# A change to a kernel

A Trainium2 kernel in Tile for eight cores. Each change is traced through the code before it is run; then its result is given, and at the end why.

## The reference

~~~python
import jax, jax.numpy as jnp
from jax import lax
import numpy as np
D_MODEL = 2048
BATCH = 1
SEQ = 256
DEPTH = 2
HEAD_DIM = 128
N_HEADS = D_MODEL // HEAD_DIM
N_SB_HEADS = N_HEADS // 2
N_FOX_HEADS = N_HEADS - N_SB_HEADS
Q_BLOCK = 128
POOL_WINDOWS = (2, 4, 8, 16)
N_POOL_GROUPS = len(POOL_WINDOWS)
POOL_GROUP = D_MODEL // N_POOL_GROUPS
D_FF = ((int(8 * D_MODEL / 3) + 255) // 256) * 256
CONV_WIDTH = 3
N_MOD = 6
EPS = 1e-6
N_ATTN_LAYERS = (DEPTH + 1) // 2
N_POOL_LAYERS = DEPTH // 2
kernel_name = "stickbreak_fox_pool_convffn_adaln"
def rms_norm(x, gain):
    xf = x.astype(jnp.float32)
    y = xf * lax.rsqrt(jnp.mean(xf * xf, axis=-1, keepdims=True) + EPS)
    return (y * gain.astype(jnp.float32)).astype(x.dtype)
def modulate(h, shift, scale):
    return h * (1.0 + scale[:, None, :]) + shift[:, None, :]
def attention_mixer(h, w_in, b_forget, w_out):
    B, S, D = h.shape
    proj = h @ w_in
    qkv = proj[..., :3 * D].reshape(B, S, 3, N_HEADS, HEAD_DIM)
    q = qkv[:, :, 0].transpose(0, 2, 1, 3)
    k = qkv[:, :, 1].transpose(0, 2, 1, 3)
    v = qkv[:, :, 2].transpose(0, 2, 1, 3)
    f_logit = proj[..., 3 * D:].astype(jnp.float32) + b_forget.astype(jnp.float32)
    F = jnp.cumsum(jax.nn.log_sigmoid(f_logit), axis=1).transpose(0, 2, 1)
    nb = S // Q_BLOCK
    q_blocks = q.reshape(B, N_HEADS, nb, Q_BLOCK, HEAD_DIM).transpose(2, 0, 1, 3, 4)
    F_blocks = F.reshape(B, N_FOX_HEADS, nb, Q_BLOCK).transpose(2, 0, 1, 3)
    starts = jnp.arange(nb, dtype=jnp.int32) * Q_BLOCK
    s_idx = jnp.arange(S)
    v_sb, v_fx = v[:, :N_SB_HEADS], v[:, N_SB_HEADS:]
    scale = HEAD_DIM ** -0.5
    def block(args):
        qb, Fq, start = args
        t_idx = start + jnp.arange(Q_BLOCK)
        z = jnp.einsum('bhqd,bhkd->bhqk', qb, k).astype(jnp.float32) * scale
        z_sb, z_fx = z[:, :N_SB_HEADS], z[:, N_SB_HEADS:]
        strict = s_idx[None, :] < t_idx[:, None]
        log_rest = jnp.where(strict, jax.nn.log_sigmoid(-z_sb), 0.0)
        log_after = lax.cumsum(log_rest, axis=3, reverse=True) - log_rest
        w_sb = jnp.where(strict, jnp.exp(jax.nn.log_sigmoid(z_sb) + log_after), 0.0)
        o_sb = jnp.einsum('bhqk,bhkd->bhqd', w_sb.astype(v.dtype), v_sb)
        causal = s_idx[None, :] <= t_idx[:, None]
        logits = z_fx + Fq[..., :, None] - F[:, :, None, :]
        p = jax.nn.softmax(jnp.where(causal, logits, -jnp.inf), axis=-1)
        o_fx = jnp.einsum('bhqk,bhkd->bhqd', p.astype(v.dtype), v_fx)
        return jnp.concatenate([o_sb, o_fx], axis=1)
    out = lax.map(block, (q_blocks, F_blocks, starts))
    out = out.transpose(1, 0, 3, 2, 4).reshape(B, S, D)
    return out @ w_out
def pool_mixer(h, w_pool, pool_scale):
    B, S, D = h.shape
    hf = h.astype(jnp.float32).reshape(B, S, N_POOL_GROUPS, POOL_GROUP)
    cs = jnp.cumsum(hf, axis=1)
    pos = jnp.arange(S)
    diffs = []
    for g, w in enumerate(POOL_WINDOWS):
        c_g = cs[:, :, g]
        lagged = jnp.pad(c_g, ((0, 0), (w, 0), (0, 0)))[:, :S]
        count = jnp.minimum(pos + 1, w).astype(jnp.float32)[None, :, None]
        diffs.append((c_g - lagged) / count - hf[:, :, g])
    d = jnp.stack(diffs, axis=2).astype(h.dtype)
    y = jnp.einsum('bsgc,gce->bsge', d, w_pool).reshape(B, S, D)
    return y * pool_scale
def conv_ffn(h, w_up, conv_w, conv_b, w_down):
    S = h.shape[1]
    u = h @ w_up
    up = jnp.pad(u, ((0, 0), (CONV_WIDTH - 1, 0), (0, 0)))
    y = conv_b
    for i in range(CONV_WIDTH):
        y = y + up[:, i:i + S] * conv_w[i]
    a, g = jnp.split(y, 2, axis=-1)
    return (jax.nn.silu(g) * a) @ w_down
def setup_float32(seed: int = 0) -> dict:
    key = jax.random.key(0)
    ks = jax.random.split(key, 16)
    n = jax.random.normal
    D, F2 = D_MODEL, 2 * D_FF
    return {
        "x": n(ks[0], (BATCH, SEQ, D), jnp.float32),
        "c": n(ks[1], (BATCH, D), jnp.float32),
        "w_mod": n(ks[2], (DEPTH, D, N_MOD * D), jnp.float32) * (0.5 * D ** -0.5),
        "b_mod": n(ks[3], (DEPTH, N_MOD * D), jnp.float32) * 0.02,
        "norm_gain": 1.0 + 0.1 * n(ks[4], (DEPTH, 2, D), jnp.float32),
        "w_attn_in": n(ks[5], (N_ATTN_LAYERS, D, 3 * D + N_FOX_HEADS), jnp.float32) * D ** -0.5,
        "b_forget": jax.random.uniform(ks[6], (N_ATTN_LAYERS, N_FOX_HEADS), jnp.float32, 1.0, 4.0),
        "w_attn_out": n(ks[7], (N_ATTN_LAYERS, D, D), jnp.float32) * D ** -0.5,
        "w_pool": n(ks[8], (N_POOL_LAYERS, N_POOL_GROUPS, POOL_GROUP, POOL_GROUP), jnp.float32) * POOL_GROUP ** -0.5,
        "pool_scale": 1.0 + 0.1 * n(ks[9], (N_POOL_LAYERS, D), jnp.float32),
        "w_up": n(ks[10], (DEPTH, D, F2), jnp.float32) * D ** -0.5,
        "conv_w": n(ks[11], (DEPTH, CONV_WIDTH, F2), jnp.float32) * CONV_WIDTH ** -0.5,
        "conv_b": n(ks[12], (DEPTH, F2), jnp.float32) * 0.02,
        "w_down": n(ks[13], (DEPTH, D_FF, D), jnp.float32) * D_FF ** -0.5,
        "final_gain": 1.0 + 0.1 * n(ks[14], (D,), jnp.float32),
    }
def reference_float32(x, c, w_mod, b_mod, norm_gain, w_attn_in, b_forget, w_attn_out, w_pool, pool_scale,
              w_up, conv_w, conv_b, w_down, final_gain):
    cond = jax.nn.silu(c)
    for l in range(DEPTH):
        mod = cond @ w_mod[l] + b_mod[l]
        sh1, sc1, g1, sh2, sc2, g2 = jnp.split(mod, N_MOD, axis=-1)
        h = modulate(rms_norm(x, norm_gain[l, 0]), sh1, sc1)
        i = l // 2
        if l % 2 == 0:
            y = attention_mixer(h, w_attn_in[i], b_forget[i], w_attn_out[i])
        else:
            y = pool_mixer(h, w_pool[i], pool_scale[i])
        x = x + g1[:, None, :] * y
        h = modulate(rms_norm(x, norm_gain[l, 1]), sh2, sc2)
        x = x + g2[:, None, :] * conv_ffn(h, w_up[l], conv_w[l], conv_b[l], w_down[l])
    return rms_norm(x, final_gain)
_drawn_inputs = setup_float32
def setup_float32(seed=0):
    import zlib
    import numpy as np
    out = dict(_drawn_inputs(seed))
    spreads = {}
    factors = {'conv_b': 7.199}
    for name, (base, spread) in spreads.items():
        noise = np.random.default_rng([zlib.crc32(name.encode()), seed]).standard_normal(out[name].shape)
        drawn = base * np.exp(spread * noise) if base else spread * noise
        out[name] = __import__('jax').numpy.asarray(drawn.astype(out[name].dtype))
    for name, factor in factors.items():
        out[name] = (out[name] * factor).astype(out[name].dtype)
    return out
def setup_inputs():
    return {k: jnp.asarray(v).astype(jnp.bfloat16) for k, v in setup_float32(0).items()}
def reference(**inputs):
    out = reference_float32(**{k: v.astype(jnp.float32) for k, v in inputs.items()})
    return jax.tree.map(lambda v: v.astype(jnp.bfloat16), out)
~~~

## The kernel

This version passes the check below. Parts that the changes do not touch are left out, as marked.

~~~python
import ml_dtypes
import numpy as np
from concourse import bass, mybir
F32 = mybir.dt.float32
BF = mybir.dt.bfloat16
ACT = mybir.ActivationFunctionType
OP = mybir.AluOpType
AX = mybir.AxisListType
GROUPS = [list(range(8))]
D = 2048
KT = 16
FF = 5632
HID = 704
C0 = 384
C1 = HID - C0
EPS = 1e-6
NEG = -1e30
DEPTH_IN_FLIGHT = 3
WM = 6
UP_ORDER = ((0, 1, 2, 5, 3, 4), (5, 0, 1, 2, 3, 4))
def input_shard_spec():
    eight = ("core_a", "core_b", "hbm")
    return {
        "x": (None, None, eight),
        "w_attn_out": (None, None, eight),
        "w_pool": (None, ("core_a", "core_b"), None, "hbm"),
        "w_down": (None, eight, None),
    }
def _tables():
# ... lines 30 to 40 left out
    for r in range(8):
# ... lines 42 to 46 left out
        band[r, :, 2] = ((lag + 128 >= 0) & (lag + 128 < w)).astype(np.float32)
        stick = 1.0 if r < 4 else 0.0
        per[r, :, 0] = 1.0 - stick
        per[r, :, 1] = 0.0 if r < 4 else NEG
        per[r, :, 2 + r // 2] = 1.0
        per[r, :, 8:264] = 1.0 / np.minimum(t + 1, w)
        per[r, :, 264:] = upper
        for h in range(2):
            sel[r, 2 * (r % 4) + h, h * 128 : h * 128 + 128] = 1.0
    return common.astype(bf), per, band.astype(bf), sel
def kernel(tc, ins, outs):
    nc = tc.nc
# ... lines 59 to 65 left out
    ):
# ... lines 67 to 69 left out
        t_band = nc.inline_tensor(band_np, "t_band")
        t_sel = nc.inline_tensor(sel_np, "t_sel")
        nc.scalar.preload_act_table_set("natural_log_exp_and_others")
        pid = nc.sync.partition_id()
        pid_a = nc.scalar.partition_id()
        pid_g = nc.gpsimd.partition_id()
        def ps(tag, dt=F32):
            tag = {"dn": "ms"}.get(tag, tag)
            bufs = 4
            return psm.tile([128, 512 if dt == F32 else 1024], dt, tag=tag, bufs=bufs, name=f"ps_{tag}")
        bulk = []
        def load(dst, src, behind=None):
            ins_ = nc.sync.dma_start(out=dst, in_=src)
            if behind is not None:
                tc.add_manual_dep(
# ... lines 85 to 88 left out
                )
            bulk.append(ins_)
            if len(bulk) > DEPTH_IN_FLIGHT:
                tc.add_manual_dep(
# ... lines 93 to 96 left out
                )
            return ins_
        w_mod = [ins["w_mod"][l].rearrange("(k p) c -> p k c", p=128) for l in range(2)]
        def load_mod(l, j):
            parts = []
            for q in range(2):
                w = wts.tile([128, 8, 256], BF, tag="wm", bufs=WM, name="wm")[:]
                load(w, w_mod[l][:, q * 8 : q * 8 + 8, bass.ds(pid * 256 + j * D, 256)])
                parts.append(w)
            return parts
        x_tok = cst.tile([128, 2, 256], BF, name="x_tok")
        nc.scalar.dma_start(out=x_tok[:], in_=ins["x"][0].rearrange("(b p) c -> p b c", p=128))
        common = cst.tile([128, 3, 128], BF, name="common")
        nc.scalar.dma_start(out=common[:], in_=t_common[:])
        c_rows = cst.tile([16, 128], BF, name="c_rows")
        nc.scalar.dma_start(out=c_rows[:], in_=ins["c"][0, :].rearrange("(k p) -> k p", p=128))
        vec_rows = cst.tile([16, 256], BF, name="vec_rows")
        late_rows = cst.tile([2, 256], BF, name="late_rows")
# ... lines 115 to 126 left out
        mean_w = cst.tile([128, 1], BF, name="mean_w")
        nc.vector.memset(mean_w[:], 1.0 / D)
        ones8 = cst.tile([8, 128], F32, name="ones8")
        nc.vector.memset(ones8[:], 1.0)
        neg_ones = cst.tile([128, 128], F32, name="neg_ones")
        nc.vector.memset(neg_ones[:], -1.0)
        eps_t = cst.tile([128, 1], F32, name="eps_t")
        nc.vector.memset(eps_t[:], EPS)
        one_t = cst.tile([128, 1], F32, name="one_t")
        nc.vector.memset(one_t[:], 1.0)
        class Block:
            def __init__(self, bufs):
                self.cm = tc.collective(replica_groups=GROUPS, shared_outs=[b[:] for b in bufs], sems=len(bufs))
                self.cc = self.cm.__enter__()
                self.bufs = bufs
                self.n = 0
            def send(self, dst, src, **pattern):
                recv = self.cc.sems[self.n]
                buf = self.bufs[self.n]
                self.n += 1
                inc = self.cc.remote_dma_broadcast_einops(dst, src, remote_sem=recv, **pattern)
                self.cc.wait_inc(recv, inc, acquire=[dst])
                return dst
            def gather(self, src, width):
                flat = self.bufs[self.n][:, 0 : 8 * width]
                words = flat.bitcast(F32).rearrange("p (r f) -> p r f", r=8)
                self.send(words, src.bitcast(F32), repeat="R p f -> S p R f")
                return flat.rearrange("p (r f) -> p r f", r=8)
            def alltoall(self, src):
                g = self.bufs[self.n][:, 0:2048].rearrange("p (r f) -> p r f", r=8)
                return self.send(g, src, rearrange="R p S f -> S p R f")
            def close(self):
                assert self.n == len(self.bufs)
                self.cm.__exit__(None, None, None)
        def gx(n):
            return [tmp.tile([128, 8 * 264], BF, tag="gx", bufs=8, name=f"gx{i}") for i in range(n)]
        ss_all = cst.tile([128, 8, 2], F32, name="ss_all")
        blk = Block([ss_all, *gx(2)])
        ss = cst.tile([128, 2], F32, name="ss")
        for b in range(2):
            sq0 = tmp.tile([128, 256], F32, tag="ws", name="sq0", bufs=1)
            nc.scalar.activation(sq0[:], x_tok[:, b, :], ACT.Square, scale=float(D) ** -0.5, accum_out=ss[:, b : b + 1])
        blk.send(ss_all[:], ss[:], repeat="R p t -> S p R t")
        with tc.issue_after(blk.cc.last_trigger.ins):
            nc.gpsimd.dma_start(out=late_rows[0:1, :], in_=ins["pool_scale"][:, bass.ds(pid_g * 256, 256)])
            nc.gpsimd.dma_start(
                out=late_rows[1:2, :],
                in_=ins["final_gain"][bass.ds(pid_g * 256, 256)].rearrange("(o c) -> o c", o=1),
            )
            fl = cst.tile([128, 392], F32, name="fl")
            nc.gpsimd.dma_start(out=fl[:], in_=t_fl[bass.ds(pid_g, 1)].rearrange("a p f -> (a p) f"))
            sel = cst.tile([8, 256], F32, name="sel")
            nc.gpsimd.dma_start(out=sel[:], in_=t_sel[bass.ds(pid_g, 1)].rearrange("a p f -> (a p) f"))
            bfor = cst.tile([8, 1], BF, name="bfor")
            nc.gpsimd.dma_start(out=bfor[:], in_=ins["b_forget"][0, :].rearrange("(h o) -> h o", o=1))
            wf = cst.tile([128, KT, 8], BF, name="wf")
# ... lines 183 to 185 left out
            cv_rows = wts.tile([8, 2, HID], BF, tag="wmix", name="cv_rows")
# ... lines 187 to 194 left out
        x = cst.tile([128, 2, 256], F32, name="x")
        px = ps("ms", BF)
# ... lines 197 to 202 left out
        pv = ps("ms", BF)
        nc.tensor.transpose(pv[:, 36:52], c_rows[:], ident[0:16, 0:16])
        cvec = cst.tile([128, 16], F32, name="cvec")
        nc.vector.tensor_copy(cvec[:], pv[:, 36:52])
        cond = cst.tile([128, 16], BF, name="cond")
        ce = tmp.tile([128, 16], F32, name="ce", bufs=1)
# ... lines 209 to 212 left out
        def columns(rows, n, name):
            pv2 = ps("ms", BF)
            for k in range(2):
                nc.tensor.transpose(pv2[:, k * n : k * n + n], rows[:, k * 128 : k * 128 + 128], ident[0:n, 0:n])
            v = cst.tile([128, 2, n], F32, name=name)
            nc.vector.tensor_copy(v[:], pv2[:, 0 : 2 * n].rearrange("p (k v) -> p k v", k=2))
            return v
        def do_mod(l, j, parts):
            pm = ps("ms")
# ... lines 222 to 233 left out
            res = cst.tile([128, 2], F32, name=f"mod{l}{j}")
            nc.vector.tensor_tensor(res[:], pm[:, 0:2], vec[:, :, l * 6 + j], OP.add)
            return res
        def mod(l, j):
            return do_mod(l, j, load_mod(l, j))
        def gain_of(l, n, sc):
            vec = vec_box[0]
            res = cst.tile([128, 2], F32, name=f"gain{l}{n}")
            nc.vector.scalar_tensor_tensor(res[:], sc[:], 1.0, vec[:, :, 12 + l * 2 + n], OP.add, OP.mult)
            return res
        def minus(v, name):
            res = cst.tile([128, 2], F32, name=name)
            nc.vector.tensor_scalar(res[:], v[:], -1.0, None, OP.mult)
            return res
        def half_of(t, hf):
            return t[:, :, hf * 128 : hf * 128 + 128]
        big = wts.tile([128, 6 * D], BF, tag="shared", bufs=1, name="wqkv")
        wqkv = big[:].rearrange("p (j k c) -> p j k c", j=3, k=KT)
        w_in = ins["w_attn_in"][0].rearrange("(k p) c -> p k c", p=128)
        def load_qkv(j, behind=None):
            for q in range(2):
                load(
                    wqkv[:, j, q * 8 : q * 8 + 8, :],
                    w_in[:, q * 8 : q * 8 + 8, bass.ds(pid * 256 + j * D, 256)],
                    behind,
                )
# ... lines 260 to 263 left out
        ssum = cst.tile([128, 2], F32, name="ssum0")
        nc.vector.tensor_reduce(ssum[:], ss_all[:].rearrange("p r t -> p t r"), axis=AX.X, op=OP.add)
        diag0 = tmp.tile([128, 2, 128], F32, tag="ws", name="diag0", bufs=1)
        for b in range(2):
            nc.vector.tensor_scalar(diag0[:, b, :], ident, ssum[:, b : b + 1], None, OP.mult)
        p2 = ps("ms")
        nc.tensor.matmul(p2[:, 0:256], neg_ones[:], diag0[:].rearrange("p b t -> p (b t)"), start=True, stop=True)
        rstd = cst.tile([128, 256], F32, name="rstd")
        nc.scalar.activation(rstd[:], p2[:, 0:256], ACT.Ln, bias=eps_t[:], scale=-1.0)
        nc.scalar.activation(rstd[:], rstd[:], ACT.Exp, scale=-0.5)
        xn = tmp.tile([128, 2, 256], F32, tag="spa", name="xn", bufs=1)
        nc.vector.tensor_tensor(xn[:], x[:], rstd[:].unsqueeze(1).to_broadcast([128, 2, 256]), OP.mult)
        hh = {}
        for hf in range(2):
            h = tmp.tile([128, 2, 128], BF, tag="sq", name="h")
# ... lines 279 to 289 left out
        k_sb = cst.tile([128, 2, 256], BF, name="k_sb")
        v_sb = cst.tile([128, 2, 256], BF, name="v_sb")
        neg_f = cst.tile([8, 256], F32, name="neg_f")
        bfor32 = cst.tile([8, 1], F32, name="bfor32")
        nc.vector.tensor_copy(bfor32[:], bfor[:])
        def softplus(dst, z, shape):
            a = tmp.tile(shape, F32, tag="spa", name=f"spa{shape[0]}", bufs=1)
            nc.scalar.activation(a[:], z, ACT.Abs)
            nc.scalar.activation(a[:], a[:], ACT.Exp, scale=-1.0)
            nc.scalar.activation(a[:], a[:], ACT.Ln, bias=one_t[0 : shape[0], :])
            nc.vector.scalar_tensor_tensor(dst, z, 0.0, a[:], OP.max, OP.add)
        blk = Block(gx(4))
        oo = {}
        def attention(hf):
# ... lines 304 to 307 left out
            q_sb = tmp.tile([128, 2, 128], BF, name="q_sb")
            def project(j):
                pq = ps("up")
                for hd in range(2):
                    for k in range(KT):
                        nc.tensor.matmul(
                            pq[:, hd * 128 : hd * 128 + 128],
                            wqkv[:, j, k, hd * 128 : hd * 128 + 128],
                            h[:, k, :],
                            start=(k == 0),
                            stop=(k == KT - 1),
                        )
                return pq[:, 0:256].rearrange("p (h t) -> p h t", h=2)
            nc.scalar.activation(q_sb[:], project(0), ACT.Copy, scale=128.0**-0.5)
            yield
            pf = ps("ms")
            for k in range(KT):
                nc.tensor.matmul(pf[0:8, 0:128], wf[:, k, :], h[:, k, :], start=(k == 0), stop=(k == KT - 1))
            zn = tmp.tile([8, 128], F32, tag="y0", name="zn")
            nc.vector.tensor_scalar(zn[:], pf[0:8, 0:128], bfor32[:], -1.0, OP.add, OP.mult)
            spf = tmp.tile([8, 128], F32, tag="y1", name="spf")
# ... lines 329 to 340 left out
            pvv = ps("up")
# ... lines 342 to 364 left out
            zs = ps("ms")
            scores(zs, None)
            lg = ps("ms")
# ... lines 368 to 372 left out
            mx = tmp.tile([128, 2], F32, name="mx")
            nc.vector.tensor_reduce(mx[:], lg[:, 0:n].rearrange("p (h k) -> p h k", h=2), axis=AX.X, op=OP.max)
            nc.vector.tensor_scalar(mx[:], mx[:], -1.0, None, OP.mult)
            sp = tmp.tile([128, n], F32, tag="part", name=f"sp{hf}")
            softplus(sp[:], zs[:, 0:n], [128, n])
            pe = tmp.tile([128, n], F32, tag="part", name=f"pe{hf}")
            sm = tmp.tile([128, 2], F32, name="sm")
# ... lines 380 to 389 left out
            pn = tmp.tile([128, n], BF, tag="pn", name=f"pn{hf}", bufs=1)
# ... lines 391 to 395 left out
            zr = ps("ms")
            scores(zr, sp[:].rearrange("p (h b t) -> p h b t", h=2, b=nk))
            ws = tmp.tile([128, n], BF, tag="ws", name=f"ws{hf}", bufs=1)
            nc.scalar.activation(ws[:], zr[:, 0:n], ACT.Exp, bias=stick_bias)
            yield
            pt = ps("ms", BF)
            for i in range(2 * nk):
                nc.tensor.transpose(pt[:, i * 128 : i * 128 + 128], pn[:, i * 128 : i * 128 + 128], ident)
            wfx = tmp.tile([128, n], BF, tag="wfx", name=f"wfx{hf}", bufs=1)
            nc.vector.tensor_copy(wfx[:], pt[:, 0:n])
            yield
            po = ps("up")
            for hd in range(2):
                dst = po[:, hd * 128 : hd * 128 + 128]
                mm = [(w, kb) for w in (ws, wfx) for kb in range(nk)]
                for i, (w, kb) in enumerate(mm):
                    nc.tensor.matmul(
# ... lines 413 to 415 left out
                        start=(i == 0),
                        stop=(i == len(mm) - 1),
                    )
            o = tmp.tile([128, 256], BF, tag="sq", name="o")
            nc.vector.tensor_copy(o[:], po[:, 0:256])
            oo[hf] = blk.gather(o[:], 256).rearrange("p r (k t) -> p (r k) t", k=2)
        def step(gen, n=1):
            for _ in range(n):
                next(gen, None)
# ... lines 425 to 436 left out
        wo = wts.tile([128, KT, 256], BF, tag="wo", name="wo")
# ... lines 438 to 442 left out
        cv_mix = cst.tile([8, 128], BF, name="cv_mix")
        for s in range(2):
            nc.vector.tensor_copy(cv_mix[:, s * 64 : s * 64 + 64], cv_rows[:, s, 640:704])
        pc = ps("ms", BF)
        for mt in range(11):
            row = cv_rows[:, mt // 5, mt % 5 * 128 : mt % 5 * 128 + 128] if mt < 10 else cv_mix[:]
            nc.tensor.transpose(pc[:, mt * 8 : mt * 8 + 8], row, ident[0:8, 0:8])
        cvv = cst.tile([128, 88], F32, name="cvv")
        nc.vector.tensor_copy(cvv[:], pc[:, 0:88])
        cv3 = cvv[:].rearrange("p (m v) -> p m v", v=8)
        nws = cst.tile([128, 2, 11], F32, name="nws")
        for l in range(2):
            nc.vector.scalar_tensor_tensor(
                nws[:, l, :], cv3[:, :, l * 3], -1.0, cv3[:, :, l * 3 + 1], OP.mult, OP.subtract
            )
            nc.vector.tensor_tensor(nws[:, l, :], nws[:, l, :], cv3[:, :, l * 3 + 2], OP.subtract)
        step(qa)
        step(qb, 3)
        def tap(l, t, mt):
            c = mt * 8 + (l * 3 + t if t < 3 else 6 + l)
            return cvv[:, c : c + 1]
        def residual(hf, p, g):
            for k in range(2):
                xv = x[:, k, hf * 128 : hf * 128 + 128]
                nc.vector.scalar_tensor_tensor(xv, p[:, k * 128 : k * 128 + 128], g[:, k : k + 1], xv, OP.mult, OP.add)
        def squares(hf):
            sq = tmp.tile([128, 2, 128], BF, name="sq")
            nc.scalar.activation(sq[:], half_of(x, hf), ACT.Square)
            return sq
        def mean_square(sq):
            p1 = ps("ms")
            for k in range(2):
                nc.tensor.matmul(p1[:, 0:1], sq[:, k, :], mean_w[:], start=(k == 0), stop=(k == 1))
            return p1[:, 0:1]
        halo = {}
        def send_norm(hf, gain, width, front=None):
            w = 2 * width + 2
            sq = squares(hf)
            pay = tmp.tile([128, 264], BF, name="payload", bufs=3)
            for k in range(2):
                nc.vector.tensor_scalar(
                    pay[:, k * width + width - 128 : k * width + width],
                    x[:, k, hf * 128 : hf * 128 + 128],
                    gain[:, k : k + 1],
                    None,
                    OP.mult,
                )
            if front is not None:
                v = pay[:, 0:260].rearrange("p (k t) -> p k t", k=2)
                nc.vector.tensor_copy(v[:, :, 0:2], front)
                halo[hf] = v[:, :, 128:130]
            yield
            nc.vector.tensor_copy(pay[:, 2 * width : w].bitcast(F32), mean_square(sq))
            yield blk.gather(pay[:, 0:w], w), w
        def sum_squares(g, w):
            g32 = g.rearrange("p r f -> p (r f)").bitcast(F32).rearrange("p (r f) -> p r f", r=8)
            s = tmp.tile([128, 1], F32, name="ssum")
            nc.vector.tensor_reduce(
                s[:], g32[:, :, w // 2 - 1 : w // 2].rearrange("p r f -> p (r f)"), axis=AX.X, op=OP.add
            )
            return s
        rs = {}
        def send_ffn(hf, gain, nsh):
            front = halo[0] if hf else nsh[:].unsqueeze(2).to_broadcast([128, 2, 2])
            yield from send_norm(hf, gain, 130, front)
        def recv_ffn(l, hf, g, w):
            if hf == 0:
                rs[l] = tmp.tile([128, 258], F32, name="rs", bufs=1)
            s = sum_squares(g, w)
            diag = tmp.tile([128, 128], F32, name="diag", bufs=1)
            nc.vector.tensor_scalar(diag[:], ident, s[:], None, OP.mult)
            p = ps("ms")
            nc.tensor.matmul(p[:, 0:128], neg_ones[:], diag[:], start=True, stop=True)
            r = rs[l][:, 2 + hf * 128 : 130 + hf * 128]
            nc.scalar.activation(r, p[:, 0:128], ACT.Ln, bias=eps_t[:], scale=-1.0)
            nc.scalar.activation(r, r, ACT.Exp, scale=-0.5)
            lo = 2 if hf == 0 else 0
            scale = rs[l][:, hf * 128 + lo : hf * 128 + 130].unsqueeze(1).to_broadcast([128, 2, 130 - lo])
            for r in range(8):
                v = g[:, r, 0:260].rearrange("p (k t) -> p k t", k=2)[:, :, lo:130]
                (nc.gpsimd if r % 3 == 2 else nc.vector).tensor_tensor(v, v, scale, OP.mult)
            return lambda k: g[:, k // 2, (k % 2) * 130 : (k % 2) * 130 + 130]
        def load_up(l, c):
            w = ins["w_up"][l].rearrange("(k p) c -> p k c", p=128)
            lo, n = ((0, C0), (C0, C1))[c]
            ts = []
            for b in range(2):
                t = wts.tile([128, 16 * n], BF, tag=f"wup{c}", bufs=2, name="wup")
                t = t[:].rearrange("p (k s c) -> p k s c", k=8, s=2)
                for q in range(2):
                    for s in range(2):
                        k = b * 8 + q * 4
                        load(
                            t[:, q * 4 : q * 4 + 4, s, :],
                            w[:, k : k + 4, bass.ds(pid * HID + s * FF + lo, n)],
                        )
                ts.append(t)
            return ts
        def mix_up(chunks):
            mix = wts.tile([128, KT, 128], BF, tag="wmix", bufs=1, name="wmix")
            for b in range(2):
                for s in range(2):
                    nc.gpsimd.tensor_copy(
                        mix[:, b * 8 : b * 8 + 8, s * 64 : s * 64 + 64], chunks[1][b][:, :, s, 256:320]
                    )
            chunks.append(mix)
        def load_down(l, tag):
            t = wts.tile([128, 6 * D], BF, tag=tag, bufs=1, name="wdn")
            v = t[:].rearrange("p (k c) -> p k c", k=6)
            nc.vector.memset(v[64:128, 5, :], 0.0)
            src = ins["w_down"][l]
            for g in range(4):
                c = slice(g * 512, g * 512 + 512)
                load(v[:, 0:5, c], src[0:640, c].rearrange("(k p) c -> p k c", p=128))
                if g == 0:
                    load(v[0:64, 5, :], src[640:704, :])
            return v
        cbias = cst.tile([128, 2, 11], F32, name="cbias")
        def up_proj(hf, h, w, cv, act):
            def mm(dst, lhs):
                for k in range(KT):
                    nc.tensor.matmul(dst, lhs(k), h(k), start=(k == 0), stop=(k == KT - 1))
            def cols(s, mt):
                c, lo = (0, mt * 128) if mt < 3 else (1, mt * 128 - C0)
                return lambda k: w[c][k // 8][:, k % 8, s, lo : lo + 128]
            def conv(lhs, mt, name, act_fill, dve_fill):
                p = ps("up")
                mm(p[:, 0:130], lhs)
                y = tmp.tile([128, 128], F32, name=name)
                bias = cbias[:, cv, mt : mt + 1]
                if hf == 0:
                    nc.vector.scalar_tensor_tensor(
                        bias, p[:, 0:1], nws[:, cv, mt : mt + 1], tap(cv, 3, mt), OP.mult, OP.add
                    )
                nc.scalar.activation(y[:], p[:, 2:130], ACT.Identity, bias=bias, scale=tap(cv, 2, mt))
                act_fill()
                nc.vector.scalar_tensor_tensor(y[:], p[:, 1:129], tap(cv, 1, mt), y[:], OP.mult, OP.add)
                nc.vector.scalar_tensor_tensor(y[:], p[:, 0:128], tap(cv, 0, mt), y[:], OP.mult, OP.add)
                dve_fill()
                return y
            class Gate:
                def __init__(self, mt, n, yg):
                    self.mt, self.n, self.yg = mt, n, yg
                    self.e = tmp.tile([128, 128], F32, name="sig")[0:n, :]
                    self.done = 0
                def exp(self):
                    nc.scalar.activation(self.e, self.yg, ACT.Exp, scale=-1.0)
                def ln(self):
                    nc.scalar.activation(self.e, self.e, ACT.Ln, bias=one_t[0 : self.n, :])
                def sigmoid(self):
                    nc.scalar.activation(self.e, self.e, ACT.Exp, scale=-1.0)
                def times(self):
                    nc.vector.tensor_tensor(self.ya, self.ya, self.yg, OP.mult)
                def store(self):
                    nc.vector.tensor_tensor(act[0 : self.n, self.mt, :], self.ya, self.e, OP.mult)
            def nothing():
                pass
            last = None
            order = UP_ORDER[hf]
            for mt in order:
                final = mt == order[-1]
                def finish_act():
                    if last is not None:
                        last.sigmoid()
                def finish_dve():
                    if last is not None:
                        last.times()
                        last.store()
                if mt == 5:
                    y = conv(lambda k: w[2][:, k, :], 10, "y0", finish_act, finish_dve)
                    yg = tmp.tile([64, 128], F32, name="yg64", bufs=1)
                    nc.vector.tensor_copy(yg[:], y[64:128, :])
                    last = Gate(5, 64, yg[:])
                    last.ya = y[0:64, :]
                    last.exp()
                    last.ln()
                else:
                    yg = conv(cols(1, mt), 5 + mt, "y1", finish_act, finish_dve)
                    yield
                    last = Gate(mt, 128, yg[:])
                    if final:
                        last.exp()
                        def rest():
                            last.ln()
                            last.sigmoid()
                    else:
                        def rest():
                            last.exp()
                            last.ln()
                    if mt == 2 and hf == 0:
                        mix_up(w)
                    last.ya = conv(cols(0, mt), mt, "y0", rest, nothing)[:]
                yield
            last.times()
            last.store()
        def down_proj(hf, act, w, lead):
            part = tmp.tile([128, KT, 128], BF, tag="part", name="part")
            order = UP_ORDER[hf]
            def mm(p, m, ks):
                i = m % 4
                for k in ks:
                    nc.tensor.matmul(
                        p[:, i * 128 : i * 128 + 128],
                        w[:, k, m * 128 : m * 128 + 128],
                        act[:, k, :],
                        start=(k == order[0]),
                        stop=(k == order[-1]),
                    )
            banks = [ps("dn") for _ in range(lead)]
            for g in range(lead):
                mm(banks[g], g * 4, order[:-1])
            for g in range(lead):
                mm(banks[g], g * 4, order[-1:])
            for g in range(4):
                if g >= lead:
                    banks.append(ps("dn"))
                    mm(banks[g], g * 4, order)
                p = banks[g]
                for i in range(1, 4):
                    mm(p, g * 4 + i, order)
                view = part[:, g * 4 : g * 4 + 4, :].rearrange("p m t -> p (m t)")
                if g == 3:
                    nc.scalar.copy(view[:, 0:256], p[:, 0:256])
                    nc.vector.tensor_copy(view[:, 256:512], p[:, 256:512])
                elif g % 2 == 0:
                    nc.scalar.copy(view, p[:])
                else:
                    nc.vector.tensor_copy(view, p[:])
                if g < 3:
                    yield
            yield blk.alltoall(part[:].rearrange("p (s k) t -> p s (k t)", k=2))
        def reduce_own(rcv):
            p = ps("ms")
            for r in range(8):
                nc.tensor.matmul(p[:, 0:256], ident, rcv[:, r, :], start=(r == 0), stop=(r == 7))
            return p
        def weave(main, side):
            result = None
            for i, got in enumerate(main):
                result = got
                for gen in side.get(i, ()):
                    next(gen, None)
            return result
        def once(fn):
            fn()
            yield
        def up_act(hf, h, wup, cv, side):
            act = tmp.tile([128, 6, 128], BF, name="act")
            nc.gpsimd.memset(act[64:128, 5, :], 0.0)
            weave(up_proj(hf, h, wup, cv, act), side)
            return act
        def attn_out(hf):
            p = ps("dn")
            for mt in range(2):
                for k in range(KT):
                    nc.tensor.matmul(
                        p[:, mt * 128 : mt * 128 + 128],
                        wo[:, k, mt * 128 : mt * 128 + 128],
                        oo[hf][:, k, :],
                        start=(k == 0),
                        stop=(k == KT - 1),
                    )
            residual(hf, p, g1)
        wup0 = [load_up(0, 0), load_up(0, 1)]
        wdn0 = load_down(0, "wd0")
        wm05 = load_mod(0, 5)
        wm11 = load_mod(1, 1)
        wm12 = load_mod(1, 2)
        wpc = wts.tile([128, 4, 256], BF, name="wpc")
        load(wpc[:], ins["w_pool"][0, 0].rearrange("(k p) c -> p k c", p=128))
        band = cst.tile([128, 3, 128], BF, name="band")
        nc.gpsimd.dma_start(out=band[:], in_=t_band[bass.ds(pid_g, 1)].rearrange("a p b f -> (a p) b f"))
        h0 = {}
        attn_out(0)
        gain2 = gain_of(0, 1, do_mod(0, 4, wm04))
        nsh2 = minus(do_mod(0, 3, wm03), "nsh2")
        f0a = send_ffn(0, gain2, nsh2)
        next(f0a)
        h0[0] = next(f0a)
        attn_out(1)
        f0b = send_ffn(1, gain2, nsh2)
        next(f0b)
        h0[1] = next(f0b)
        blk.close()
        wpool = wts.tile([128, 4, 1024], BF, tag="wo", name="wpool")
        wpool_v = wpool[:].rearrange("p g (k c) -> p (g k) c", k=4)
        def build_pool():
            for g in range(4):
                nc.vector.tensor_scalar(
                    wpool[:, g, :], wpc[:].rearrange("p k c -> p (k c)"), fl[:, 2 + g : 3 + g], None, OP.mult
                )
        p_tok = cst.tile([128, 2, 256], BF, name="p_tok")
        h1 = {}
        rcv = {}
        mods = {}
        def between(hf):
            residual(hf, reduce_own(rcv[hf]), mods["g2"])
            sent = send_norm(hf, mods["gainp"], 128)
            next(sent)
            yield
            g, w = next(sent)
            yield
            if hf == 0:
                build_pool()
            s = sum_squares(g, w)
            nc.scalar.activation(s[:], s[:], ACT.Ln, bias=eps_t[:])
            nc.scalar.activation(s[:], s[:], ACT.Exp, scale=-0.5)
            p = ps("dn")
            for k in range(KT):
                nc.tensor.matmul(
                    p[:, 0:256],
                    g[:, k // 2, (k % 2) * 128 : (k % 2) * 128 + 128],
                    wpool_v[:, k, :],
                    start=(k == 0),
                    stop=(k == KT - 1),
                )
            nc.scalar.activation(p_tok[:, hf, :], p[:, 0:256], ACT.Copy, scale=s[:])
            yield
            pd = ps("ms")
            for k in range(2):
                dst = pd[:, k * 128 : k * 128 + 128]
                ch = slice(k * 128, k * 128 + 128)
                if hf == 1:
                    nc.tensor.matmul(dst, p_tok[:, 0, ch], band[:, 2, :], start=True, stop=False)
                nc.tensor.matmul(dst, p_tok[:, hf, ch], band[:, hf, :], start=(hf == 0), stop=True)
            d = tmp.tile([128, 256], F32, tag="ws", name="d", bufs=1)
            nc.vector.tensor_tensor(
                d[:].rearrange("p (k t) -> p k t", k=2),
                pd[:, 0:256].rearrange("p (k t) -> p k t", k=2),
                inv_count[:, hf * 128 : hf * 128 + 128].unsqueeze(1).to_broadcast([128, 2, 128]),
                OP.mult,
            )
            residual(hf, d, mods["gp"])
            sent = send_ffn(hf, mods["gain3"], mods["nsh3"])
            next(sent)
            yield
            h1[hf] = next(sent)
            yield
        parts = {}
        def mod05():
            mods["g2"] = do_mod(0, 5, wm05)
            parts["14"] = load_mod(1, 4)
        def mod11():
            mods["gainp"] = gain_of(1, 0, do_mod(1, 1, wm11))
            parts["13"] = load_mod(1, 3)
        def mod12():
            mods["gp"] = cst.tile([128, 2], F32, name="gp")
            nc.vector.tensor_tensor(mods["gp"][:], do_mod(1, 2, wm12)[:], late[:, :, 0], OP.mult)
        def mod14():
            mods["gain3"] = gain_of(1, 1, do_mod(1, 4, parts["14"]))
        def mod13():
            mods["nsh3"] = minus(do_mod(1, 3, parts["13"]), "nsh3")
        def mod15():
            mods["g4"] = do_mod(1, 5, parts["15"])
        wup1 = []
        def up1_first():
            wup1.append(load_up(1, 0))
        hB = {}
        def recv_b(l, sent):
            hB[l] = recv_ffn(l, 1, *sent[1])
        blk = Block(gx(6))
        act = up_act(0, recv_ffn(0, 0, *h0[0]), wup0, 0, {10: [once(mod05)]})
        rcv[0] = weave(
            down_proj(0, act, wdn0, 2), {0: [once(mod11)], 2: [once(lambda: recv_b(0, h0))]}
        )
        ga = between(0)
        act = up_act(
            1,
            hB[0],
            wup0,
            0,
            {
                0: [once(mod12)],
                5: [once(up1_first), ga],
                6: [once(mod14)],
                7: [ga],
                9: [once(mod13)],
                10: [ga],
            },
        )
        wup1.append(load_up(1, 1))
        wdn1 = load_down(1, "shared")
        rcv[1] = weave(down_proj(1, act, wdn0, 4), {0: [ga], 1: [ga]})
        parts["15"] = load_mod(1, 5)
        gb = between(1)
        act = up_act(0, recv_ffn(1, 0, *h1[0]), wup1, 1, {0: [gb], 2: [gb], 7: [gb], 8: [gb], 10: [gb]})
        blk.close()
        blk = Block(gx(4))
        def finish(hf):
            residual(hf, reduce_own(rcv[hf]), mods["g4"])
            sq = squares(hf)
            xf = tmp.tile([128, 2, 128], BF, name="xf", bufs=1)
            for k in range(2):
                nc.vector.tensor_scalar(
                    xf[:, k, :], x[:, k, hf * 128 : hf * 128 + 128], late[:, k, 1:2], None, OP.mult
                )
            yield
            ms = mean_square(sq)
            pt = ps("ms", BF)
            for k in range(2):
                nc.tensor.transpose(pt[:, k * 128 : k * 128 + 128], xf[:, k, :], ident)
            pay = tmp.tile([128, 264], BF, name="payload", bufs=3)
            nc.vector.tensor_copy(pay[:, 256:258].bitcast(F32), ms)
            nc.vector.tensor_copy(pay[:, 0:256], pt[:, 0:256])
            g = blk.gather(pay[:, 0:258], 258)
            yield
            s = sum_squares(g, 258)
            nc.scalar.activation(s[:], s[:], ACT.Ln, bias=eps_t[:])
            nc.scalar.activation(s[:], s[:], ACT.Exp, scale=-0.5)
            res = tmp.tile([128, 8, 256], BF, tag="part", name="res")
            nc.vector.tensor_scalar(res[:, 0:5, :], g[:, 0:5, 0:256], s[:], None, OP.mult)
            nc.scalar.activation(res[:, 5:8, :], g[:, 5:8, 0:256], ACT.Copy, scale=s[:])
            nc.sync.dma_start(out=out[0, hf * 128 : hf * 128 + 128, :], in_=res[:].rearrange("p r f -> p (r f)"))
            yield
        rcv[0] = weave(down_proj(0, act, wdn1, 2), {2: [once(lambda: recv_b(1, h1))]})
        fa = finish(0)
        act = up_act(1, hB[1], wup1, 1, {3: [once(mod15)], 4: [fa], 6: [fa]})
        rcv[1] = weave(down_proj(1, act, wdn1, 4), {1: [fa]})
        fb = finish(1)
        step(fb, 3)
        blk.close()
~~~

## The check

Each version is built for the chip and then run in the instruction-level simulator with its race detector on. The run must end, and the outputs must be finite and agree with the reference within bounds. A version can fail by a data race, a semaphore race, a deadlock, NaN or inf, wrong values, a read of memory that it has not written, or a refusal by the build. The simulator fills memory that was never written with NaN and refuses most reads of bytes that still belong to an earlier tile. Tile gives a tile its slot at its first write; tiles of one tag take their slots in the order in which the code first writes them, while other ready work may be reordered; a deadlock over slots is found when the kernel is built.

## Change 1, to the kernel above

~~~diff
--- before.py
+++ after.py
@@ -73,8 +73,9 @@
         pid = nc.sync.partition_id()
         pid_a = nc.scalar.partition_id()
         pid_g = nc.gpsimd.partition_id()
+        spare = ["ms"]
         def ps(tag, dt=F32):
-            tag = {"dn": "ms"}.get(tag, tag)
+            tag = {"dn": "ms", "ms": spare[0]}.get(tag, tag)
             bufs = 4
             return psm.tile([128, 512 if dt == F32 else 1024], dt, tag=tag, bufs=bufs, name=f"ps_{tag}")
         bulk = []
@@ -505,7 +506,7 @@
         def send_ffn(hf, gain, nsh):
             front = halo[0] if hf else nsh[:].unsqueeze(2).to_broadcast([128, 2, 2])
             yield from send_norm(hf, gain, 130, front)
-        def recv_ffn(l, hf, g, w):
+        def recv_ffn(l, hf, g, w, shared=(2, 5)):
             if hf == 0:
                 rs[l] = tmp.tile([128, 258], F32, name="rs", bufs=1)
             s = sum_squares(g, w)
@@ -520,7 +521,7 @@
             scale = rs[l][:, hf * 128 + lo : hf * 128 + 130].unsqueeze(1).to_broadcast([128, 2, 130 - lo])
             for r in range(8):
                 v = g[:, r, 0:260].rearrange("p (k t) -> p k t", k=2)[:, :, lo:130]
-                (nc.gpsimd if r % 3 == 2 else nc.vector).tensor_tensor(v, v, scale, OP.mult)
+                (nc.gpsimd if r in shared else nc.vector).tensor_tensor(v, v, scale, OP.mult)
             return lambda k: g[:, k // 2, (k % 2) * 130 : (k % 2) * 130 + 130]
         def load_up(l, c):
             w = ins["w_up"][l].rearrange("(k p) c -> p k c", p=128)
@@ -542,7 +543,7 @@
             mix = wts.tile([128, KT, 128], BF, tag="wmix", bufs=1, name="wmix")
             for b in range(2):
                 for s in range(2):
-                    nc.gpsimd.tensor_copy(
+                    nc.vector.tensor_copy(
                         mix[:, b * 8 : b * 8 + 8, s * 64 : s * 64 + 64], chunks[1][b][:, :, s, 256:320]
                     )
             chunks.append(mix)
@@ -565,77 +566,98 @@
             def cols(s, mt):
                 c, lo = (0, mt * 128) if mt < 3 else (1, mt * 128 - C0)
                 return lambda k: w[c][k // 8][:, k % 8, s, lo : lo + 128]
-            def conv(lhs, mt, name, act_fill, dve_fill):
-                p = ps("up")
-                mm(p[:, 0:130], lhs)
-                y = tmp.tile([128, 128], F32, name=name)
-                bias = cbias[:, cv, mt : mt + 1]
-                if hf == 0:
+            class Conv:
+                def __init__(self, lhs, mt, name):
+                    self.lhs, self.mt, self.name = lhs, mt, name
+                def newest(self):
+                    self.p = p = ps("up")
+                    mm(p[:, 0:130], self.lhs)
+                    self.y = tmp.tile([128, 128], F32, name=self.name)
+                    mt = self.mt
+                    bias = cbias[:, cv, mt : mt + 1]
+                    if hf == 0:
+                        nc.vector.scalar_tensor_tensor(
+                            bias, p[:, 0:1], nws[:, cv, mt : mt + 1], tap(cv, 3, mt), OP.mult, OP.add
+                        )
+                    nc.scalar.activation(self.y[:], p[:, 2:130], ACT.Identity, bias=bias, scale=tap(cv, 2, mt))
+                def older(self, t):
+                    y = self.y[:]
                     nc.vector.scalar_tensor_tensor(
-                        bias, p[:, 0:1], nws[:, cv, mt : mt + 1], tap(cv, 3, mt), OP.mult, OP.add
+                        y, self.p[:, t : t + 128], tap(cv, t, self.mt), y, OP.mult, OP.add
                     )
-                nc.scalar.activation(y[:], p[:, 2:130], ACT.Identity, bias=bias, scale=tap(cv, 2, mt))
-                act_fill()
-                nc.vector.scalar_tensor_tensor(y[:], p[:, 1:129], tap(cv, 1, mt), y[:], OP.mult, OP.add)
-                nc.vector.scalar_tensor_tensor(y[:], p[:, 0:128], tap(cv, 0, mt), y[:], OP.mult, OP.add)
-                dve_fill()
-                return y
-            class Gate:
-                def __init__(self, mt, n, yg):
-                    self.mt, self.n, self.yg = mt, n, yg
-                    self.e = tmp.tile([128, 128], F32, name="sig")[0:n, :]
-                    self.done = 0
-                def exp(self):
+            class Unit:
+                def __init__(self, mt):
+                    self.mt, self.n = mt, 128
+                    if mt == 5:
+                        self.n = 64
+                        self.convs = [Conv(lambda k: w[2][:, k, :], 10, "y0")]
+                    else:
+                        self.convs = [Conv(cols(1, mt), 5 + mt, "y1"), Conv(cols(0, mt), mt, "y0")]
+                def split(self):
+                    y = self.convs[0].y
+                    if self.mt == 5:
+                        yg = tmp.tile([64, 128], F32, name="yg64", bufs=1)
+                        nc.vector.tensor_copy(yg[:], y[64:128, :])
+                        y = yg
+                    self.yg = y[:]
+                def exp_ln(self):
+                    self.e = tmp.tile([128, 128], F32, name="sig")[0 : self.n, :]
                     nc.scalar.activation(self.e, self.yg, ACT.Exp, scale=-1.0)
-                def ln(self):
                     nc.scalar.activation(self.e, self.e, ACT.Ln, bias=one_t[0 : self.n, :])
                 def sigmoid(self):
                     nc.scalar.activation(self.e, self.e, ACT.Exp, scale=-1.0)
                 def times(self):
+                    self.ya = self.convs[-1].y[0 : self.n, :]
                     nc.vector.tensor_tensor(self.ya, self.ya, self.yg, OP.mult)
                 def store(self):
                     nc.vector.tensor_tensor(act[0 : self.n, self.mt, :], self.ya, self.e, OP.mult)
-            def nothing():
-                pass
-            last = None
             order = UP_ORDER[hf]
-            for mt in order:
-                final = mt == order[-1]
-                def finish_act():
-                    if last is not None:
-                        last.sigmoid()
-                def finish_dve():
-                    if last is not None:
-                        last.times()
-                        last.store()
-                if mt == 5:
-                    y = conv(lambda k: w[2][:, k, :], 10, "y0", finish_act, finish_dve)
-                    yg = tmp.tile([64, 128], F32, name="yg64", bufs=1)
-                    nc.vector.tensor_copy(yg[:], y[64:128, :])
-                    last = Gate(5, 64, yg[:])
-                    last.ya = y[0:64, :]
-                    last.exp()
-                    last.ln()
-                else:
-                    yg = conv(cols(1, mt), 5 + mt, "y1", finish_act, finish_dve)
-                    yield
-                    last = Gate(mt, 128, yg[:])
-                    if final:
-                        last.exp()
-                        def rest():
-                            last.ln()
-                            last.sigmoid()
-                    else:
-                        def rest():
-                            last.exp()
-                            last.ln()
-                    if mt == 2 and hf == 0:
-                        mix_up(w)
-                    last.ya = conv(cols(0, mt), mt, "y0", rest, nothing)[:]
+            units = [Unit(mt) for mt in order]
+            steps = [(u, s) for u in units for s in range(len(u.convs))]
+            dve_fill = [[] for _ in range(len(steps) + 3)]
+            act_fill = [[] for _ in range(len(steps) + 3)]
+            first = 0
+            for u in units[:-1]:
+                j = first + len(u.convs) - 1
+                act_fill[first + 1].append(u.exp_ln)
+                act_fill[first + 2].append(u.sigmoid)
+                dve_fill[j + 1].append(u.times)
+                dve_fill[j + 2].append(u.store)
+                first = j + 1
+            final = units[-1]
+            before = None
+            for i, (u, s) in enumerate(steps):
+                cv_now = u.convs[s]
+                cv_now.newest()
+                if before is not None:
+                    ub, sb = before
+                    ub.convs[sb].older(0)
+                    if sb == 0:
+                        ub.split()
+                for f in dve_fill[i]:
+                    f()
+                cv_now.older(1)
+                for f in act_fill[i]:
+                    f()
+                before = (u, s)
+                if u is final and s == 0:
+                    for f in dve_fill[i + 1]:
+                        f()
+                    dve_fill[i + 1] = []
+                    cv_now.older(0)
+                    u.split()
+                    before = None
+                if u is final and s == 1:
+                    u.exp_ln()
+                    u.sigmoid()
+                    cv_now.older(0)
+                    u.times()
+                    u.store()
+                elif hf == 0 and i == 4:
+                    mix_up(w)
                 yield
-            last.times()
-            last.store()
         def down_proj(hf, act, w, lead):
+            spare[0] = "up"
             part = tmp.tile([128, KT, 128], BF, tag="part", name="part")
             order = UP_ORDER[hf]
             def mm(p, m, ks):
@@ -687,6 +709,7 @@
             fn()
             yield
         def up_act(hf, h, wup, cv, side):
+            spare[0] = "ms"
             act = tmp.tile([128, 6, 128], BF, name="act")
             nc.gpsimd.memset(act[64:128, 5, :], 0.0)
             weave(up_proj(hf, h, wup, cv, act), side)
@@ -747,7 +770,7 @@
             s = sum_squares(g, w)
             nc.scalar.activation(s[:], s[:], ACT.Ln, bias=eps_t[:])
             nc.scalar.activation(s[:], s[:], ACT.Exp, scale=-0.5)
-            p = ps("dn")
+            p = ps("ms")
             for k in range(KT):
                 nc.tensor.matmul(
                     p[:, 0:256],
@@ -798,12 +821,12 @@
         def up1_first():
             wup1.append(load_up(1, 0))
         hB = {}
-        def recv_b(l, sent):
-            hB[l] = recv_ffn(l, 1, *sent[1])
+        def recv_b(l, sent, **shared):
+            hB[l] = recv_ffn(l, 1, *sent[1], **shared)
         blk = Block(gx(6))
-        act = up_act(0, recv_ffn(0, 0, *h0[0]), wup0, 0, {10: [once(mod05)]})
+        act = up_act(0, recv_ffn(0, 0, *h0[0]), wup0, 0, {5: [once(lambda: recv_b(0, h0, shared=range(8)))], 10: [once(mod05)]})
         rcv[0] = weave(
-            down_proj(0, act, wdn0, 2), {0: [once(mod11)], 2: [once(lambda: recv_b(0, h0))]}
+            down_proj(0, act, wdn0, 4), {0: [once(mod11)]}
         )
         ga = between(0)
         act = up_act(
@@ -854,7 +877,7 @@
             nc.scalar.activation(res[:, 5:8, :], g[:, 5:8, 0:256], ACT.Copy, scale=s[:])
             nc.sync.dma_start(out=out[0, hf * 128 : hf * 128 + 128, :], in_=res[:].rearrange("p r f -> p (r f)"))
             yield
-        rcv[0] = weave(down_proj(0, act, wdn1, 2), {2: [once(lambda: recv_b(1, h1))]})
+        rcv[0] = weave(down_proj(0, act, wdn1, 4), {0: [once(lambda: recv_b(1, h1))]})
         fa = finish(0)
         act = up_act(1, hB[1], wup1, 1, {3: [once(mod15)], 4: [fa], 6: [fa]})
         rcv[1] = weave(down_proj(1, act, wdn1, 4), {1: [fa]})
~~~

### Trace

1. The hunks, in order.
 - `ps` gains `spare`: "dn" maps to "ms", and "ms" maps to `spare[0]`. Four PSUM banks per tag.
 - `recv_ffn` gains `shared=(2, 5)`, which picks the engine for the eight in-place scalings of `g`.
 - `mix_up` copies on `nc.vector` instead of `nc.gpsimd` (tag wmix).
 - `up_proj` is rewritten: `Conv`, `Unit`, `steps`, `act_fill`, `dve_fill`. It touches tags up, y0, y1, sig, yg64, and `cbias` and `act`.
 - `down_proj` sets `spare[0] = "up"`, and `up_act` sets it back to "ms".
 - `between`: `p = ps("dn")` becomes `ps("ms")`.
 - `recv_b` passes `shared`. For layer 0 it moves to side entry 5 of the first `up_act`, for layer 1 to entry 0 of `down_proj`. Two leads go from 2 to 4.

2. `spare`. The lookup is a single `.get`, so "dn" always gives "ms" and is never mapped twice. In `down_proj(..., 4)` the list `banks` takes all four "ms" banks. Could a side job then wait for a bank that is only freed later? `spare[0] = "up"` runs at the generator's first `next`, so `do_mod` in `mod11` and `recv_ffn` in `recv_b(1, h1)` take "up" banks. The convolution's "up" tiles have all had their last reads emitted by then. Both segments of `ga` inside the second `down_proj` also take "up". The call `recv_ffn(1, 0, *h1[0])` is evaluated before `up_act` resets `spare`, so it takes an "up" bank, whose reader (the Ln) follows at once. No cycle over banks appears.

3. Lead 4. For each bank g, `mm(banks[g], g * 4, order[:-1])` opens columns 0:128 with `start` at `k == order[0]`, and the second loop closes the group with `order[-1:]`. Only afterwards do i = 1..3 start in the same bank. By the Trainium skill's PSUM page, a first matmul clears the written bits of the whole bank but leaves the data, and the closed group needs no more additions. This is sound.

4. `recv_b(0, h0, shared=range(8))` at entry 5. Is `h0[1]` set by then? `h0[1] = next(f0b)` precedes `blk.close()`, and `rs[0]` is written by `recv_ffn(0, 0, ...)`, the argument of the same `up_act`. Its reads of `rs[0]` columns 128 to 257 include the two written for half 0. GpSimd works on SBUF only here: `v` and `scale` are both SBUF tiles. For layer 1, `h1[1]` comes from the fifth step of `gb`, at entry 10, and `down_proj` follows. Closed.

5. Yield count. The old body yields twice per pair and once for `mt == 5`: 11. The new body yields once per entry of `steps`: 5·2 + 1 = 11, indices 0 to 10. All side indices still fire.

6. `mix_up`. With `hf == 0` the order is 0,1,2,5,3,4, so steps 0–5 are units 0,1,2, step 6 is unit 5, 7–8 unit 3, 9–10 unit 4. `elif hf == 0 and i == 4` appends `w[2]`, and the lambda for unit 5 is called at step 6. VectorE reads and writes SBUF there, which is legal. For half 1 `w[2]` already exists.

7. Slots of y0, y1, sig. The pool's default count is in left-out lines. Does the passing code bound it? There the next gate's `y1` is written before `last.times()` reads the earlier `yg`, so y1 needs at least 2, and y0, y1 and sig share the default. With 2: y1#2 is written at i=4, and y1#0's last reader is `u0.times` at i=2. y0#2 at i=5 needs `u0.store`, at i=3. y0#3 (unit 5) at i=6 needs `u1.store` at i=5. y0#4 at i=8 needs `u2.store` at i=7. y0#5 at i=10 needs `u5.store` at i=8. sig of unit 5 at i=7 needs `u1.store` at i=5; sig of unit 3 at i=8 needs `u2.store` at i=7. None waits on later code.

8. The fill tables for an ordinary unit. Unit 0: first=0, j=1, so `act_fill[1]` holds `exp_ln`, `act_fill[2]` `sigmoid`, `dve_fill[2]` `times`, `dve_fill[3]` `store`. Emission order: exp_ln at 1; times, then sigmoid at 2; store at 3. `store` reads `self.e` after `sigmoid` wrote it. At i=2 `older(0)` of the value convolution comes before `times`. Correct.

9. The tables for unit 5, which has one convolution. In half 0, first=6 and `j = first + len(u.convs) - 1` = 6. Then `act_fill[7]` gets `exp_ln`, `act_fill[8]` `sigmoid`, `dve_fill[7]` `times`, `dve_fill[8]` `store`. At i=7, `older(0)` and `split` run, then `u2.store` and `u5.times`, then `u5.exp_ln`. At i=8 which of `store` and `sigmoid` is emitted first? The loop body runs `for f in dve_fill[i]: f()`, then `cv_now.older(1)`, then `for f in act_fill[i]: f()`. So `u5.store` precedes `u5.sigmoid`.

10. What `store` reads then. `exp_ln` leaves `e = ln(1 + exp(-yg))`; only `sigmoid` turns it into `exp(-e)`. Dependencies follow the order in which code accesses a tile, so `store` gets the logarithm and the later `sigmoid` is ordered behind it as an overwrite that nobody reads. `act[0:64, 5, :]` holds `ya * yg * softplus(-yg)` instead of `ya * yg * sigmoid(yg)`. It is a tracked order, hence no race, and the value is finite.

11. Half 1: order 5,0,1,2,3,4, first=0, j=0. `act_fill[2]` has `sigmoid` and `dve_fill[2]` has `store`: the same inversion at i=2. So both halves and both layers are hit.

12. The final unit. At i=9 `u3.times`, then `u3.sigmoid`; the early run of `dve_fill[10]` emits `u3.store` after the sigmoid. At i=10 the order is `older(1)`, `exp_ln`, `sigmoid`, `older(0)`, `times`, `store`. That is right, and `before = None` prevents a second `older(0)`.

13. Size of the error. 64 of 704 hidden columns per core are wrong. At yg = -2 the factor is 2.13 instead of 0.12; at -1, 1.31 instead of 0.27; at 1, 0.31 instead of 0.73. With gates of spread near 1, the mean square of the error in those columns is roughly three to four times that of the proper silu, so with a share of 9 % the FFN output is off by roughly half its size. Times a modulation gate near 0.3, that is about a tenth of `x` per layer, far above bf16 rounding.

14. Weighing. The slot, bank and side-job questions close. The inversion in steps 9 to 11 is certain on every schedule and raises no error on the way. The forecast is a run that ends with finite outputs that miss the reference. What remains open is the unstated width of the bounds, and slot behaviour in left-out lines.

Verdict before the run: it gives wrong values (chance of passing: 4 in 100).

### Result

The version gave wrong values.

~~~text
AssertionError: relative error 2.791710e-01 > 2e-2
assert 0.27917102889209994 < 0.02
~~~

## Trying a fix

Steps 9 to 11 of the trace found this fault. The message's 2.791710e-01 against the bound 2e-2 is unit 5 of `UP_ORDER`, columns 640 to 703 of `HID`, stored from `ln(1 + exp(-yg))` because `store` precedes `sigmoid` in both halves. The repair keys `sigmoid` to `j + 1`.

~~~diff
--- before.py
+++ after.py
@@ -621,5 +621,5 @@
                 j = first + len(u.convs) - 1
                 act_fill[first + 1].append(u.exp_ln)
-                act_fill[first + 2].append(u.sigmoid)
+                act_fill[j + 1].append(u.sigmoid)
                 dve_fill[j + 1].append(u.times)
                 dve_fill[j + 2].append(u.store)
~~~

For two convolutions `j + 1` equals `first + 2`, so nothing moves there. For unit 5 it is `first + 1`: `exp_ln` is appended first, `sigmoid` follows in the same list, and `store` comes one index later, at 8 in half 0 and 2 in half 1. No tile, bank or yield is added, and `sig` is released no later. The remaining risk is a second numeric slip hidden behind the first one; the recount of the final unit found none. Chance of passing: 90 in 100.

The patched version passed the check.

The run confirms that keying `sigmoid` to `j + 1` cures the fault; it was not run on a chip. Only unit 5 moves: its `sigmoid` now follows `exp_ln` within one step, which gives up the step between them. Running `act_fill[i]` before `dve_fill[i]` would, by the code, also put the sigmoid before the store. The run does not prove the other hunks one by one.

## Why change 1 failed

Dependencies on a tile follow the order in which the code writes its accesses, so a `store` written before its producer reads the older contents, and no race is reported. In the first kernel `conv` called `finish_act`, with the sigmoid, before `finish_dve`, with the store, for every unit but the last, whether it had one convolution or two; the last unit ran its sigmoid in `rest` and its store after the loop.

A chip would compute the same wrong product, by the code; not run.

The trace in hindsight. Steps 9 and 10 decided it, and step 11 extends it to half 1. They name the real cause, and the repair changes exactly the index of that sigmoid.

Step 13 contains one false figure: "three to four times that of the proper silu". With gates of spread 1, the mean squares are about 1.7 for the error and 0.36 for silu, a ratio near 4.8, so the FFN output is off by about two thirds rather than "roughly half". The step rests on guessed spreads.

The result settles the width of the bound, 2e-2. The patched version differs from the failing one only in where that sigmoid is placed and passes, so the slot, bank and side-job questions of steps 2 to 7 close for the simulator. Step 7 did not see the default slot count; it worked from a lower bound of 2 drawn from the passing code.

To carry over. When work is placed into per-step fill lists, compute the step of each producer and consumer for every unit length, here the one-convolution unit. Where both fall in one step, check which list the loop runs first.
